# A change to a kernel

A Trainium2 kernel in Tile. Each change is traced through the code before it is run; then its result is given, and at the end why.

## The inputs

From the reference program:

~~~python
D_MODEL = 1024
BATCH = 1
SEQ = 512
DEPTH = 1
D_MIX = D_MODEL
D_NSA = D_MIX // 2
D_CONV = D_MIX - D_NSA
HEAD_DIM = 64
N_HEADS = D_NSA // HEAD_DIM
N_KV = 2
REP = N_HEADS // N_KV
KV_W = N_KV * HEAD_DIM
N_GATES = 3 * N_HEADS
D_IN = D_NSA + 6 * KV_W + N_GATES + 3 * D_CONV
L_CMP = 32
S_CMP = 16
L_SLC = 64
N_SEL = 16
WINDOW = 512
Q_BLOCK = 128
CMP_HIDDEN = 256
CONV_W = 3
D_FF = 2816
N_BUCKETS = 32
MAX_DIST = 128
RMS_EPS = 1e-6
NEG = -1e30
FORCE_BONUS = 1e4
kernel_name = "hybrid_nsa_shortconv_convffn_block"
_drawn_inputs = setup_inputs
def setup_inputs(seed: int = 0) -> dict:
    key = jax.random.key(seed)
    ks = jax.random.split(key, 20)
    def nrm(k, shape, scale):
        return jax.random.normal(k, shape, jnp.float32) * scale
    return {
        'x': nrm(ks[0], (BATCH, SEQ, D_MODEL), 1.0),
        'norm_mix_pre': 1.0 + nrm(ks[1], (DEPTH, D_MODEL), 0.05),
        'norm_mix_post': 1.0 + nrm(ks[2], (DEPTH, D_MODEL), 0.05),
        'norm_ffn_pre': 1.0 + nrm(ks[3], (DEPTH, D_MODEL), 0.05),
        'norm_ffn_post': 1.0 + nrm(ks[4], (DEPTH, D_MODEL), 0.05),
        'w_in': nrm(ks[5], (DEPTH, D_MODEL, D_IN), D_MODEL ** -0.5),
        'pe_cmp_k': nrm(ks[6], (DEPTH, L_CMP, HEAD_DIM), 0.5),
        'pe_cmp_v': nrm(ks[7], (DEPTH, L_CMP, HEAD_DIM), 0.5),
        'w_cmp_k1': nrm(ks[8], (DEPTH, L_CMP * HEAD_DIM, CMP_HIDDEN), (L_CMP * HEAD_DIM) ** -0.5),
        'w_cmp_k2': nrm(ks[9], (DEPTH, CMP_HIDDEN, HEAD_DIM), CMP_HIDDEN ** -0.5),
        'w_cmp_v1': nrm(ks[10], (DEPTH, L_CMP * HEAD_DIM, CMP_HIDDEN), (L_CMP * HEAD_DIM) ** -0.5),
        'w_cmp_v2': nrm(ks[11], (DEPTH, CMP_HIDDEN, HEAD_DIM), CMP_HIDDEN ** -0.5),
        'rel_bias': nrm(ks[12], (N_HEADS, N_BUCKETS), 0.5),
        'conv_mix_w': nrm(ks[13], (DEPTH, CONV_W, D_CONV), CONV_W ** -0.5),
        'w_out': nrm(ks[14], (DEPTH, D_MIX, D_MODEL), D_MIX ** -0.5),
        'w_ffn_up': nrm(ks[15], (DEPTH, D_MODEL, 2 * D_FF), D_MODEL ** -0.5),
        'ffn_conv_w': nrm(ks[16], (DEPTH, CONV_W, 2 * D_FF), CONV_W ** -0.5),
        'w_ffn_down': nrm(ks[17], (DEPTH, D_FF, D_MODEL), D_FF ** -0.5),
    }
def setup_inputs(seed=0):
    import zlib
    import numpy as np
    out = dict(_drawn_inputs(seed))
    spreads = {}
    factors = {'pe_cmp_k': 3.597}
    for name, (base, spread) in spreads.items():
        noise = np.random.default_rng([zlib.crc32(name.encode()), seed]).standard_normal(out[name].shape)
        drawn = base * np.exp(spread * noise) if base else spread * noise
        out[name] = jnp.asarray(drawn.astype(out[name].dtype))
    for name, factor in factors.items():
        out[name] = (out[name] * factor).astype(out[name].dtype)
    return out
~~~

## The kernel

This version passes the check below.

~~~python
import math
from contextlib import ExitStack, nullcontext
import numpy as np
import concourse.bass as bass
import concourse.tile as tile
from concourse import mybir
from concourse._compat import with_exitstack
from concourse.masks import make_identity
F32 = mybir.dt.float32
F32R = mybir.dt.float32r
AF = mybir.ActivationFunctionType
ALU = mybir.AluOpType
AX = mybir.AxisListType
S = 512
D = 1024
P = 128
NT = S // P
KT = D // P
HD = 64
NH = 8
NG = 2
NB = 32
NCMP = 31
DFF = 2816
NF = DFF // P
EPS = 1e-6
BIG = 1e30
ORDER = ("c1 q2:4 h0 q2:4 h1 q3:4 h2 q3:4 h3 g0:4 h4 g0:4 h5 x0:4 h6 x0:4 h7 s b0 "
         "g1 x1 b1 g2 x2 b2 g3 x3 b3")
LOADS = "T0 g w T1 T2 w b T3 T4 T5 w T6 T7", "x0 x1 v x2 x3 s0", "s1"
T_TILES = 20
WARM = 8
def f32(ap):
    return ap.bitcast(F32)
class Stream:
    def __init__(self, tc, nc, raw, ring, items, loads=3, splits=2):
        self.tc, self.nc, self.raw, self.ring, self.items = tc, nc, raw, ring, items
        self.loads, self.splits = loads, splits
        self.raws, self.tiles = [], []
        self.at = 0
        self.early = False
        self.pool_lo = set()
        self.pieces = {}
        self.other = {}
    def _load(self):
        n = len(self.raws)
        src, cols, name = self.items[n][:3]
        t = self.raw.tile([P, 1024], F32, tag="raw", name=f"raw_{name}")
        self.nc.sync.dma_start(t[:, :cols], src)
        self.raws.append(t)
    def _split(self):
        n = len(self.tiles)
        _, cols, name = self.items[n][:3]
        pool, tag, bufs = self.other.get(name, (self.ring, "ring", None))
        t = pool.tile([P, 2, 1024], F32R, tag=tag, bufs=bufs, name=f"w_{name}")
        eng = self.nc.gpsimd if name in self.pool_lo else self.nc.vector
        step = self.pieces.get(name, cols)
        for c in range(0, cols, step):
            cs = slice(c, c + step)
            self.nc.scalar.activation(t[:, 0, cs], self.raws[n][:, cs], AF.Copy)
            eng.tensor_tensor(t[:, 1, cs], self.raws[n][:, cs], f32(t[:, 0, cs]), op=ALU.subtract)
        self.tiles.append(t)
    def ahead(self, splits, loads):
        last = len(self.items)
        while len(self.tiles) < min(self.at + splits, last):
            while len(self.raws) <= len(self.tiles):
                self._load()
            with self.tc.high_priority(30) if self.early else nullcontext():
                self._split()
        while len(self.raws) < min(self.at + loads, last):
            self._load()
    def next(self, ahead=None):
        ahead = self.splits if ahead is None else ahead
        self.ahead(1, 1)
        t = self.tiles[self.at]
        self.at += 1
        self.ahead(ahead, ahead + self.loads)
        return t
@with_exitstack
def block_kernel(ctx: ExitStack, tc: tile.TileContext, a, out):
    nc = tc.nc
    MM = nc.tensor.matmul
    act = nc.scalar.activation
    const = ctx.enter_context(tc.tile_pool(name="const", bufs=1))
    rawp = ctx.enter_context(tc.tile_pool(name="rawp", bufs=3))
    ringp = ctx.enter_context(tc.tile_pool(name="ringp", bufs=4))
    hpool = ctx.enter_context(tc.tile_pool(name="hpool", bufs=1))
    ps = ctx.enter_context(tc.tile_pool(name="ps", bufs=1, space=bass.MemoryType.PSUM))
    dram = ctx.enter_context(tc.tile_pool(name="dram", bufs=1, space=bass.MemoryType.DRAM))
    def bank(tag, bufs, name):
        return ps.tile([P, 512], F32, tag=tag, bufs=bufs, name=name)
    mm_bank = lambda name: bank("mm", 3, name)
    sc_bank = lambda name: bank("sc", 2, name)
    pt_bank = lambda name: bank("pt", 2, name)
    o_bank = lambda name: bank("o", 1, name)
    def split(hi, lo, src):
        act(hi, src, AF.Copy)
        nc.vector.tensor_tensor(lo, src, f32(hi), op=ALU.subtract)
    VK = [0, 2, 5, KT]
    items = [(a["w_v"][:, 280 * VK[n]:280 * VK[n + 1]], 280 * (VK[n + 1] - VK[n]), f"v{n}") for n in range(3)]
    wt = lambda n, name: (a["w_t"][n].rearrange("p k c -> p (k c)"), 1024, name)
    c1 = lambda c: (a["w_c1"][c].rearrange("p l c -> p (l c)"), 1024, f"c1_{c}")
    items += [wt(2, "k0"), wt(3, "k1"), wt(0, "c0"), wt(4, "q0"), wt(5, "q1"), wt(1, "c1")]
    named = {"q2": wt(6, "q2"), "q3": wt(7, "q3")}
    named.update({f"h{c}": c1(c) for c in range(8)})
    named.update({f"{n}{c}": wt(8 + 3 * c + k, f"t{n}{c}") for c in range(4) for k, n in enumerate("gxb")})
    steps = {"s": 1, "q2": 8, "q3": 8, "c1": 8}
    steps.update({f"h{c}": 2 for c in range(8)})
    steps.update({f"{n}{c}": 8 for c in range(4) for n in "gxb"})
    order = []
    for what in ORDER.split():
        name, _, count = what.partition(":")
        order.append((name, int(count) if count else steps[name]))
    assert {n for n, _ in order} == set(steps) and all(sum(c for n, c in order if n == k) == v for k, v in steps.items())
    done_by = lambda names: max(sum(c for _, c in order[:n + 1]) for n, (k, _) in enumerate(order) if k in names)
    PRE1, PRE2, TOTAL = done_by(["q2", "q3", "c1"]), done_by(["s"]), sum(steps.values())
    seen = {"c1"}
    for name, _ in order:
        if name not in seen and name in named:
            items.append(named[name])
            seen.add(name)
    OK = [4, 5, 6, 7, 0, 1, 2, 3]
    items += [(a["w_o"][k * P:(k + 1) * P, :], 1024, f"o{k}") for k in OK]
    UP = [m + h * NF for m in range(NF) for h in range(2)]
    items += [(a["w_u"][m].rearrange("p k c -> p (k c)"), 1024, f"u{m}") for m in UP]
    items += [(a["w_d"][f * P:(f + 1) * P, :], 1024, f"d{f}") for f in range(NF)]
    W = Stream(tc, nc, rawp, ringp, items)
    W.pieces["v0"] = 280
    W.pool_lo |= {f"c1_{c}" for c in range(8)}
    def mm3(dst, wh, wl, xh, xl, first, last):
        MM(dst, wh, xh, start=first, stop=False)
        MM(dst, wh, xl, start=False, stop=False)
        MM(dst, wl, xh, start=False, stop=last)
    opool_cm = tc.tile_pool(name="opool", bufs=2)
    opool = opool_cm.__enter__()
    ph1_cm = tc.tile_pool(name="ph1", bufs=1)
    ph1 = ph1_cm.__enter__()
    def r16(name, dt=F32):
        return ph1.tile([P, 4096], dt, tag="r16", bufs=3, name=name)
    def t2(name):
        return ph1.tile([P, 520], F32, tag="t2", bufs=3, name=name)
    startup = tc.manual_schedule()
    startup.__enter__()
    first = const.tile([P, 1], F32, name="first")
    nc.vector.memset(first, 0.0)
    act(first, first, AF.Exp)
    gT = const.tile([P, KT], F32, name="gT")
    xT = r16("xT").rearrange("p (k s) -> p k s", k=KT)
    xt = r16("xt").rearrange("p (t d) -> p t d", t=NT)
    oh = t2("oh")
    relT = const.tile([NB, NH], F32, name="relT")
    zero = ph1.tile([P, S], F32R, tag="pth", bufs=2, name="zero")
    nc.vector.memset(f32(zero), 0.0)
    wu = mm_bank("wu")
    for n in range(WARM):
        MM(wu, zero[:, :P], zero, start=n == 0, stop=n == WARM - 1)
    vec = t2("vec")
    vbig = ph1.tile([NH, P], F32, tag="gz", bufs=1, name="vbig")
    nc.gpsimd.memset(vbig, BIG)
    vd = dram.tile([NH, 640], F32, name="vd")
    vrows = [dram.tile([P, 4 * 640], F32, name=f"vrows{n}") for n in range(2)]
    def load(what):
        if what == "w":
            W.ahead(0, len(W.raws) + 1)
        elif what == "g":
            nc.sync.dma_start(gT, a["g_mix_pre"])
        elif what == "b":
            nc.sync.dma_start(oh[:NB, :S], a["onehot"])
            nc.sync.dma_start(relT, a["relT"])
        elif what == "v":
            nc.sync.dma_start(vd[:, :S], vec[:NH, :S])
            nc.sync.dma_start(vd[:, S:], vbig)
        elif what[0] == "s":
            n = int(what[1])
            nc.sync.dma_start(vrows[n], bass.AP(tensor=vd.tensor, offset=vd.offset + n * 4 * 640,
                                                ap=[[0, P], [1, 4 * 640]]))
        elif what[0] == "T":
            k = int(what[1])
            nc.sync.dma_start(xT[:, k, :], a["xT"][k * P:(k + 1) * P, :])
        else:
            t = int(what[1])
            nc.sync.dma_start(xt[:, t, :], a["x"][t * P:(t + 1) * P, :])
    for what in LOADS[0].split():
        load(what)
    mhalf = const.tile([P, 1], F32, name="mhalf")
    nc.gpsimd.memset(mhalf, -0.5)
    ident = const.tile([P, P], F32, name="ident")
    make_identity(nc, ident)
    zc = [ph1.tile([P, NH, 32], F32, name=f"zc{n}") for n in range(2)]
    bd = ph1.tile([P, 2, 4, P], F32R, name="bd")
    for z in zc:
        nc.gpsimd.memset(z, 0.0)
    nc.gpsimd.memset(f32(bd), 0.0)
    G = const.tile([P, NT, 24], F32, name="G")
    KC = const.tile([P, 2, NG, 32], F32R, name="KC")
    VC = const.tile([P, NG, 2, HD], F32R, name="VC")
    def rstd_of(ss, name):
        r = const.tile([P, 1], F32, tag="rstd", bufs=4, name=name)
        nc.gpsimd.tensor_scalar(r, ss[:, 0:1], ss[:, 1:2], EPS, op0=ALU.add, op1=ALU.add)
        nc.gpsimd.tensor_tensor(r, r, mhalf, op=ALU.pow)
        return r
    def stat(name):
        return const.tile([P, 2], F32, tag="stat", bufs=8, name=name)
    hT = hpool.tile([P, 2, KT, S], F32R, name="hT", tag="hT")
    def transposed(dst, t, src, name):
        for q in range(2):
            tr = pt_bank(f"tr_{name}_{t}_{q}")
            for k in range(4):
                nc.tensor.transpose(tr[:, k * P:(k + 1) * P],
                                    src[:, (4 * q + k) * P:(4 * q + k + 1) * P], ident)
            ks, tok = slice(4 * q, 4 * q + 4), slice(t * P, (t + 1) * P)
            split(dst[:, 0, ks, tok], dst[:, 1, ks, tok], tr.rearrange("p (k c) -> p k c", k=4))
    V2 = ph1.tile([P, NT, 2, NG, 2, HD], F32R, name="V2")
    R = const.tile([P, 2, NT], F32, name="R")
    Rb = ph1.tile([P, S], F32, name="Rb")
    ones = ph1.tile([P, P], F32, tag="ptl", bufs=2, name="ones")
    nc.gpsimd.memset(ones, 1.0)
    pvs = [o_bank("pv0"), sc_bank("pv1"), sc_bank("pv2"), pt_bank("pv3")]
    wv = []
    for k in range(KT):
        act(hT[:, 0, k, :], xT[:, k, :], AF.Copy, scale=gT[:, k:k + 1])
        nc.vector.scalar_tensor_tensor(hT[:, 1, k, :], xT[:, k, :], gT[:, k:k + 1], f32(hT[:, 0, k, :]),
                                       op0=ALU.mult, op1=ALU.subtract)
        if k == 1:
            pb = mm_bank("pb")
            MM(pb[:NH, :], relT, oh[:NB, :S], start=True, stop=True)
        if k == 3:
            act(vec[:NH, :S], pb[:NH, :], AF.Copy, scale=-1.0)
            for what in LOADS[1].split():
                load(what)
        if k == 6:
            W.ahead(1, 1)
        if k in VK:
            wv.append(W.next(0))
        w, kk = wv[-1], k - VK[len(wv) - 1]
        mv = w[:, :, kk * 280:kk * 280 + 280]
        for t in range(NT):
            pv, tok = pvs[t][:, :280], slice(t * P, (t + 1) * P)
            MM(pv, hT[:, 0, k, tok], mv[:, 0], start=k == 0, stop=False)
            MM(pv, hT[:, 1, k, tok], mv[:, 0], start=False, stop=False)
            MM(pv, hT[:, 0, k, tok], mv[:, 1], start=False, stop=k == KT - 1)
    dgs = ph1.tile([P, S], F32, tag="pth", bufs=2, name="dgs")
    for what in LOADS[2].split():
        load(what)
    def square1(t):
        ss = stat(f"ss_{t}")
        act(xt[:, t, :], xt[:, t, :], AF.Square, scale=1.0 / 32.0, accum_out=ss[:, 0:1])
        nc.gpsimd.tensor_scalar(ss[:, 0:1], ss[:, 0:1], 1.0, EPS, op0=ALU.mult, op1=ALU.add)
        nc.gpsimd.tensor_tensor(R[:, 0, t:t + 1], ss[:, 0:1], mhalf, op=ALU.pow)
        nc.vector.tensor_scalar(dgs[:, t * P:(t + 1) * P], ident, R[:, 0, t:t + 1], None, op0=ALU.mult)
    def proj_steps(p, w, k0=0, k1=KT):
        for k in range(k0, k1):
            c = slice(k * P, (k + 1) * P)
            mm3(p, w[:, 0, c], w[:, 1, c], hT[:, 0, k, :], hT[:, 1, k, :], k == 0, k == KT - 1)
            yield
    def proj(name, ahead=None):
        p = mm_bank(f"pp_{name}")
        for _ in proj_steps(p, W.next(ahead)):
            pass
        return p
    W.ahead(2, 3)
    for t in range(NT):
        square1(t)
    W.ahead(3, 3)
    pk = [proj("k0", 0), proj("k1", 0)]
    pc0 = pt_bank("pp_c0")
    wq = W.next(0)
    W.ahead(1, 2)
    for _ in proj_steps(pc0, wq, 0, 3):
        pass
    prb = mm_bank("prb")
    MM(prb, ones, dgs, start=True, stop=True)
    act(Rb, prb, AF.Copy)
    for _ in proj_steps(pc0, wq, 3, KT):
        pass
    nc.vector.tensor_scalar(R[:, 1], R[:, 0], -1.0, None, op0=ALU.mult)
    U = r16("U").rearrange("p (h u) -> p h u", h=NH)
    for n, v in enumerate(vrows):
        nc.sync.dma_start(U[:, 4 * n:4 * n + 4, :], bass.AP(tensor=v.tensor, offset=v.offset + P - 1,
                                                            ap=[[4 * 640 - 1, P], [640, 4], [1, S]]))
    def v_out(t):
        pv = pvs[t]
        r = R[:, 0, t:t + 1]
        src = pv[:, :256].rearrange("p (b d) -> p b d", d=HD)
        v2 = V2[:, t].rearrange("p b g s d -> p (b g) s d")
        act(v2[:, :, 0, :], src, AF.Copy, scale=r)
        nc.vector.scalar_tensor_tensor(v2[:, :, 1, :], src, r, f32(v2[:, :, 0, :]), op0=ALU.mult, op1=ALU.subtract)
        e = const.tile([P, 24], F32, tag="ge", bufs=2, name=f"ge_{t}")
        act(e, pv[:, 256:280], AF.Exp, scale=R[:, 1, t:t + 1])
        nc.vector.tensor_scalar(e, e, 1.0, None, op0=ALU.add)
        nc.vector.reciprocal(G[:, t, :], e)
    startup.__exit__(None, None, None)
    convw = const.tile([P, 4, 3], F32, name="convw")
    ffnw = const.tile([P, 2 * NF, 3], F32, name="ffnw")
    peT = const.tile([P, 2, 16], F32, name="peT")
    nc.sync.dma_start(peT, a["pe"])
    nc.sync.dma_start(convw, a["conv_w"])
    nc.sync.dma_start(ffnw, a["ffn_w"])
    rmask = const.tile([P, 1], F32, name="rmask")
    nc.gpsimd.memset(rmask, 1.0)
    nc.gpsimd.memset(rmask[:NCMP], 0.0)
    def normed(p, name):
        t = t2(name)[:, :S]
        nc.vector.tensor_tensor(t, p, Rb, op=ALU.mult)
        return t
    KK = r16("KK", F32R).rearrange("p (g s j b c) -> p g s j b c", g=NG, s=2, j=NT, b=2)
    for b in range(2):
        t = normed(pk[b], f"kt{b}")
        for g in range(NG):
            own = slice(g * HD, (g + 1) * HD)
            oth = slice((1 - g) * HD, (2 - g) * HD)
            src = t[own, :].rearrange("p (j c) -> p j c", j=NT)
            split(KK[own, g, 0, :, b, :], KK[own, g, 1, :, b, :], src)
            nc.sync.dma_start(f32(KK[oth, g, :, :, b, :]), f32(KK[own, g, :, :, b, :]))
    for t in range(NT):
        v_out(t)
    Q2 = r16("Q2", F32R).rearrange("p (h t) -> p h t", h=NH)
    def queries(qa, p):
        p = normed(p, f"qt{qa}")
        for e in range(2):
            own = slice(e * HD, (e + 1) * HD)
            oth = slice((1 - e) * HD, (2 - e) * HD)
            h = 2 * qa + e
            act(Q2[own, h, :], p[own, :], AF.Copy, scale=-0.125)
            nc.vector.scalar_tensor_tensor(Q2[oth, h, :], p[own, :], -0.125, f32(Q2[own, h, :]),
                                           op0=ALU.mult, op1=ALU.subtract)
    X = opool.tile([P, 16, 2, 2, NG, 32], F32R, tag="o16", name="X")
    nc.vector.memset(f32(X[:, :, :, :, :, NCMP:]), 0.0)
    def blocks(kv, p):
        p = normed(p, f"ct{kv}")
        for lh in range(2):
            x32 = ph1.tile([P, 8, NG, 32], F32, tag="t2", bufs=3, name=f"x32_{kv}_{lh}")
            for lp in range(2):
                for g in range(NG):
                    src = p[g * HD:(g + 1) * HD, :]
                    v = bass.AP(tensor=src.tensor, offset=src.offset + lp + 16 * lh,
                                ap=[src.ap[0], [2, 8], [16, NCMP]])
                    pev = peT[lp * HD:(lp + 1) * HD, kv, lh * 8:lh * 8 + 8]
                    nc.vector.tensor_tensor(
                        x32[lp * HD:(lp + 1) * HD, :, g, :NCMP], v,
                        pev[:, :, None].to_broadcast([HD, 8, NCMP]), op=ALU.add)
            ls = slice(lh * 8, lh * 8 + 8)
            split(X[:, ls, kv, 0, :, :NCMP], X[:, ls, kv, 1, :, :NCMP], x32[:, :, :, :NCMP])
    blocks(0, pc0)
    for qa in range(2):
        queries(qa, proj(f"q{qa}"))
    phs = {}
    def hidden_steps(c):
        if c == 0:
            phs[0] = mm_bank("ph")
        w = W.next()
        for l in range(2):
            l2 = 2 * c + l
            for kv in range(2):
                xs = X[:, l2, kv].rearrange("p s g n -> p (s g n)")
                for s in range(2):
                    cc = slice(l * 512 + kv * 256, l * 512 + kv * 256 + 256)
                    MM(phs[0][:, kv * 256:kv * 256 + 256], xs, w[:, s, cc],
                       start=l2 == 0 and kv == 0 and s == 0, stop=l2 == 15 and kv == 1 and s == 1)
            yield
    def second_layer():
        w2 = ph1.tile([P, 2, 2, HD], F32, tag="gz", bufs=1, name="w2")
        nc.sync.dma_start(w2, a["w_c2"])
        ph = phs[0]
        g1 = t2("g1")
        act(g1[:HD, :S], ph[HD:, :], AF.Copy)
        nc.vector.tensor_tensor(g1[:HD, :S], ph[:HD, :], g1[:HD, :S], op=ALU.add)
        act(g1[:HD, :S], g1[:HD, :S], AF.Gelu_apprx_tanh)
        pg = pt_bank("pg")
        for n in range(4):
            nc.tensor.transpose(pg[:, n * HD:(n + 1) * HD], g1[:HD, n * P:(n + 1) * P], ident[:HD, :HD])
        GT = ph1.tile([P, 2, HD], F32, tag="t2", bufs=3, name="GT")
        GV = ph1.tile([P, 2, NG, 4, 32], F32, tag="t2", bufs=3, name="GV")
        pgv = pg[:, :256].rearrange("p (v f c) -> p v f c", v=2, f=2)
        nc.vector.tensor_copy(GT, pgv[:, 0])
        for g in range(NG):
            nc.vector.tensor_copy(GV[:, :, g], pgv[:, 1, :, None, 32 * g:32 * g + 32].to_broadcast([P, 2, 4, 32]))
        pc = pt_bank("pc")
        for hf in range(2):
            MM(pc[:HD, :HD], w2[:, hf, 0, :], GT[:, hf, :], start=hf == 0, stop=hf == 1)
        split(KC[:HD, 0], KC[:HD, 1], pc[:HD, :HD].rearrange("p (g n) -> p g n", g=NG))
        nc.sync.dma_start(f32(KC[HD:]), f32(KC[:HD]))
        for g in range(NG):
            pvc = pt_bank(f"pvc{g}")
            for hf in range(2):
                MM(pvc[:, :HD], GV[:, hf, g].rearrange("p r n -> p (r n)"), w2[:, hf, 1, :],
                   start=hf == 0, stop=hf == 1)
            split(VC[:, g, 0, :], VC[:, g, 1, :], pvc[:, :HD])
    def c1_steps():
        p = mm_bank("pp_c1")
        yield from proj_steps(p, W.next())
        blocks(1, p)
    def q_steps(qa):
        p = mm_bank(f"pp_q{qa}")
        yield from proj_steps(p, W.next())
        queries(qa, p)
    def s_steps():
        second_layer()
        yield
    oTc = opool.tile([P, 2, 4, S], F32R, tag="o16", name="oTc")
    oTn = opool.tile([P, 2, 4, S], F32R, tag="o16", name="oTn")
    cz, ct = {}, {}
    def g_steps(c):
        p = mm_bank(f"pcg{c}")
        yield from proj_steps(p, W.next())
        z = cz[c] = t2(f"cz{c}")
        nc.vector.tensor_tensor(z[:, 2:S + 2], p, Rb, op=ALU.mult)
        nc.gpsimd.memset(z[:, :2], 0.0)
    def x_steps(c):
        p = mm_bank(f"pxt{c}")
        yield from proj_steps(p, W.next())
        z = cz[c]
        nc.vector.tensor_tensor(z[:, 2:S + 2], p, z[:, 2:S + 2], op=ALU.mult)
        nc.gpsimd.tensor_tensor(z[:, 2:S + 2], z[:, 2:S + 2], Rb, op=ALU.mult)
        t = ct[c] = t2(f"ct{c}")[:, :S]
        nc.gpsimd.tensor_scalar(t, z[:, 2:S + 2], convw[:, c, 2:3], 1.0, op0=ALU.mult, op1=ALU.mult)
        for tap in (1, 0):
            nc.vector.scalar_tensor_tensor(t, z[:, tap:S + tap], convw[:, c, tap:tap + 1], t,
                                           op0=ALU.mult, op1=ALU.add)
        nc.gpsimd.tensor_tensor(t, t, Rb, op=ALU.mult)
    def b_steps(c):
        p = mm_bank(f"pbg{c}")
        yield from proj_steps(p, W.next())
        nc.vector.tensor_tensor(ct[c], p, ct[c], op=ALU.mult)
        split(oTc[:, 0, c, :], oTc[:, 1, c, :], ct[c])
    kinds = {"q": q_steps, "h": hidden_steps, "g": g_steps, "x": x_steps, "b": b_steps}
    def work():
        live = {}
        for name, count in order:
            if name not in live:
                live[name] = (c1_steps() if name == "c1" else s_steps() if name == "s"
                              else kinds[name[0]](int(name[1:])))
            left[name] = left.get(name, steps[name]) - count
            for _ in range(count):
                next(live[name])
                yield
            if not left[name]:
                next(live[name], None)
    left = {}
    filler = work()
    def fill(n):
        for _ in range(n):
            next(filler, None)
    zs, pcs = {}, {}
    def compressed_scores(i):
        pcs[i] = sc_bank(f"pcs{i}")
        pcv = pcs[i].rearrange("p (h s n) -> p h s n", h=NH, s=2)
        for h in range(NH):
            MM(pcv[:, h], Q2[:, h, i * P:(i + 1) * P], KC[:, :, h // 4, :],
               start=True, stop=True)
    def compressed_softmax(i):
        nv = 8 * i + 7
        z = zs[i] = zc[i % 2]
        if i < 2:
            nc.gpsimd.memset(z[:, :, nv:], 0.0)
        pcv = pcs[i].rearrange("p (h s n) -> p h s n", h=NH, s=2)
        zv = z[:, :, :nv]
        u0 = 384 - P * i + 31
        uv = U[:, :, u0:u0 + 16 * (nv - 1) + 1:16]
        nc.vector.tensor_tensor(zv, pcv[:, :, 0, :nv], uv, op=ALU.add)
        nc.vector.tensor_tensor(zv, pcv[:, :, 1, :nv], zv, op=ALU.add)
        m = const.tile([P, NH], F32, tag="cm", bufs=2, name=f"cm{i}")
        nc.vector.tensor_reduce(m, zv, axis=AX.X, op=ALU.min)
        nc.vector.tensor_tensor(zv, zv, m[:, :, None].to_broadcast([P, NH, nv]), op=ALU.subtract)
        act(zv, zv, AF.Exp, scale=-1.0)
        sm = const.tile([P, NH], F32, tag="csm", bufs=2, name=f"csm{i}")
        nc.vector.tensor_reduce(sm, zv, axis=AX.X, op=ALU.add)
        nc.vector.reciprocal(sm, sm)
        gv = G[:, i, :].rearrange("p (h b) -> p h b", b=3)[:, :, 0]
        nc.vector.tensor_tensor(sm, sm, gv, op=ALU.mult)
        if i == 0:
            nc.vector.tensor_scalar(sm, sm, rmask, None, op0=ALU.mult)
        nc.vector.tensor_tensor(zv, zv, sm[:, :, None].to_broadcast([P, NH, nv]), op=ALU.mult)
    class Part:
        def __init__(self, i, g, bs):
            self.i, self.g, self.bs, self.n = i, g, bs, f"{i}{g}{bs[0]}"
            self.p, self.nk = {}, P * (i + 1)
            nb = len(bs)
            self.sums = const.tile([P, 4, nb], F32, tag=f"sums{nb}", bufs=2, name=f"sums{self.n}")
            self.mins = const.tile([P, 4, nb], F32, tag=f"mins{nb}", bufs=2, name=f"mins{self.n}")
        def score(self, r):
            i, g, nk = self.i, self.g, self.nk
            h = 4 * g + r
            q = Q2[:, h, i * P:(i + 1) * P]
            sc = sc_bank(f"sc{self.n}{r}")
            p = self.p[r] = ph1.tile([P, S], F32, tag="P", bufs=8, name=f"P{self.n}{r}")
            n = nk * len(self.bs)
            for s in range(2):
                k = KK[:, g, s, :i + 1, self.bs[0], :] if i else KK[:, g, s, 0].rearrange("p b c -> p (b c)")
                MM(sc[:, :n], q, k, start=s == 0, stop=s == 1)
            for b in range(len(self.bs)):
                v = p[:, b * nk:(b + 1) * nk]
                m = self.mins[:, r, b:b + 1]
                nc.vector.tensor_tensor_reduce(v, sc[:, b * nk:(b + 1) * nk], U[:, h, 384 - P * i:S], 1.0, 3e38,
                                               ALU.add, ALU.min, m)
                act(v, v, AF.Exp, bias=m, scale=-1.0, accum_out=self.sums[:, r, b:b + 1])
        def scale(self, r0=0, r1=4):
            i, g, nk, bs = self.i, self.g, self.nk, self.bs
            sums = self.sums[:, r0:r1]
            nc.vector.reciprocal(sums, sums)
            gv = G[:, i, 12 * g:12 * g + 12].rearrange("p (r b) -> p r b", b=3)
            nc.vector.tensor_tensor(sums, sums, gv[:, r0:r1, 1 + bs[0]:2 + bs[-1]], op=ALU.mult)
            for r in range(r0, r1):
                for b in range(len(bs)):
                    v = self.p[r][:, b * nk:(b + 1) * nk]
                    if r == 0:
                        nc.gpsimd.tensor_scalar(v, v, self.sums[:, r, b:b + 1], 1.0, op0=ALU.mult, op1=ALU.mult)
                    else:
                        act(v, v, AF.Copy, scale=self.sums[:, r, b:b + 1])
        def chunks(self):
            return [(b, j) for b in range(len(self.bs)) for j in range(self.i + 1)]
        def turn(self, b, j):
            tr = pt_bank(f"tr{self.n}{b}{j}")
            c0 = b * self.nk + j * P
            for r in range(4):
                nc.tensor.transpose(tr[:, r * P:(r + 1) * P], self.p[r][:, c0:c0 + P], ident)
            pth = ph1.tile([P, S], F32R, tag="pth", bufs=2, name=f"pth{self.n}{b}{j}")
            ptl = ph1.tile([P, S], F32R, tag="ptl", bufs=2, name=f"ptl{self.n}{b}{j}")
            split(pth, ptl, tr)
            return pth, ptl
        def pv(self, o, b, j, pt, first):
            v = V2[:, j, self.bs[b], self.g].rearrange("p s d -> p (s d)")
            MM(o, v, pt[0], start=first, stop=False)
            MM(o, v, pt[1], start=False, stop=False)
    def compressed_turn(i, g):
        tr = pt_bank(f"trc{i}{g}")
        nc.tensor.transpose(tr[:, :P], zs[i][:, 4 * g:4 * g + 4, :].rearrange("p r n -> p (r n)"), ident)
        if i == 0:
            for r in range(4):
                rows = slice(32 * r, 32 * r + 32)
                split(bd[rows, 0, r, :], bd[rows, 1, r, :], tr[rows, :P])
            return
        zt = ph1.tile([P, 2, P], F32R, tag="gz", bufs=1, name=f"zt{i}{g}")
        split(zt[:, 0, :], zt[:, 1, :], tr[:, :P])
        for r in range(4):
            rows = slice(32 * r, 32 * r + 32)
            nc.sync.dma_start(f32(bd[rows, :, r, :]), f32(zt[rows]))
    def compressed_pv(o, g):
        vc = VC[:, g].rearrange("p s d -> p (s d)")
        for s in range(2):
            MM(o, vc, bd[:, s].rearrange("p r c -> p (r c)"), start=False, stop=s == 1)
    def finish(o, i, g):
        tok = slice(i * P, (i + 1) * P)
        t = t2(f"olo{i}{g}")
        act(t[:HD, :S], o[HD:, :], AF.Copy)
        ov = o[:HD, :].rearrange("p (k e c) -> p k e c", e=2, c=P)
        tv = t[:HD, :S].rearrange("p (k e c) -> p k e c", e=2, c=P)
        f = ph1.tile([P, 2, P], F32, tag="gz", bufs=1, name=f"fin{i}{g}")
        for e in range(2):
            nc.vector.tensor_tensor(f[e * HD:(e + 1) * HD], ov[:, :, e, :], tv[:, :, e, :], op=ALU.add)
        split(oTn[:, 0, 2 * g:2 * g + 2, tok], oTn[:, 1, 2 * g:2 * g + 2, tok], f)
    parts = []
    for i in range(NT - 1, -1, -1):
        for g in range(NG):
            parts += [(i, g, (0, 1))] if i == 0 else [(i, g, (0,)), (i, g, (1,))]
    nsteps = len(parts)
    W.early = True
    cur = Part(*parts[0])
    for r in range(4):
        cur.score(r)
        if r % 2:
            cur.scale(r - 1, r + 1)
    o = None
    done = 0
    for n, (i, g, bs) in enumerate(parts):
        nxt = Part(*parts[n + 1]) if n + 1 < nsteps else None
        first, last = bs[0] == 0, bs[-1] == 1
        if n < 2:
            want = (PRE1, PRE2)[n]
        else:
            want = PRE2 + int((TOTAL - PRE2) * ((n - 1) / (nsteps - 2)) ** 1.3)
        inner = int((want - done) * 0.6) if n != 1 else 0
        fill(want - done - inner)
        done = want
        if n == 1:
            compressed_scores(i)
            compressed_softmax(i)
        if first:
            o = o_bank(f"o{i}{g}")
        if last and g == 1 and i:
            compressed_scores(i - 1)
            compressed_softmax(i - 1)
        todo = cur.chunks()
        pend = None
        for m in range(max(4, len(todo))):
            share = inner * (m + 1) // 4 - inner * m // 4 if m < 4 else 0
            if nxt and m < 4:
                nxt.score(m)
                fill(share // 2)
                share -= share // 2
                if m % 2:
                    nxt.scale(m - 1, m + 1)
            pt = None
            if m < len(todo):
                pt = cur.turn(*todo[m])
                if m == 0 and (first if n > 1 else last):
                    compressed_turn(i, g)
            fill(share)
            if pend:
                cur.pv(o, *pend, first and pend[:2] == todo[0])
            pend = (*todo[m], pt) if pt else None
        if pend:
            cur.pv(o, *pend, first and pend[:2] == todo[0])
        if last:
            compressed_pv(o, g)
            finish(o, i, g)
        cur = nxt
    fill(1000)
    ph1_cm.__exit__(None, None, None)
    late = ctx.enter_context(tc.tile_pool(name="late", bufs=1, reuse_waits="tile", side="right"))
    x1 = late.tile([P, NT, D], F32, name="x1")
    h2T = hpool.tile([P, 2, KT, S], F32R, tag="hT", name="h2T")
    LAST_O, LAST = 5, 3
    def token_major(w_tiles, ys, acts, on_half, on_tile, order):
        for t in range(NT):
            for hf in range(2):
                for w, k in zip(w_tiles, order):
                    one(ys[t, hf], acts, w, k, t, hf, False, k == order[-1])
                on_half(t, hf)
            on_tile(t)
    def one(y, acts, w, k, t, hf, first, last):
        oh_, ol_ = acts(k, t)
        cs = slice(hf * 512, (hf + 1) * 512)
        MM(y, oh_, w[:, 0, cs], start=first, stop=False)
        MM(y, ol_, w[:, 0, cs], start=False, stop=False)
        MM(y, oh_, w[:, 1, cs], start=False, stop=last)
    with tc.tile_pool(name="ph2", bufs=1, reuse_waits="tile") as ph2:
        g1t = ph2.tile([P, D], F32, name="g1t")
        g2t = ph2.tile([P, D], F32, name="g2t")
        nc.sync.dma_start(g1t, a["g_mix_post"].broadcast_to([P, D]))
        nc.sync.dma_start(g2t, a["g_ffn_pre"].broadcast_to([P, D]))
        nc.sync.dma_start(x1, a["x"].rearrange("(t p) d -> p t d", p=P))
        for k in OK[-LAST_O:]:
            W.other[f"o{k}"] = (ph2, "wl", LAST_O)
        def oacts(k, t):
            o_ = oTn if k < 4 else oTc
            tok = slice(t * P, (t + 1) * P)
            return o_[:, 0, k % 4, tok], o_[:, 1, k % 4, tok]
        banks = {(0, 0): pt_bank, (0, 1): pt_bank, (1, 0): mm_bank, (1, 1): mm_bank,
                 (2, 0): mm_bank, (2, 1): o_bank, (3, 0): sc_bank, (3, 1): sc_bank}
        sweep = [(1, 0), (1, 1), (2, 0), (3, 0), (3, 1), (0, 0), (0, 1), (2, 1)]
        ys = {th: banks[th](f"y{th[0]}{th[1]}") for th in sweep}
        for n, k in enumerate(OK[:-LAST_O]):
            w = W.next()
            for th in sweep:
                one(ys[th], oacts, w, k, *th, n == 0, False)
        ssq, tts = {}, {}
        def half_done(t, hf):
            if hf == 0:
                ssq[t] = stat(f"ssy{t}")
                tts[t] = ph2.tile([P, D], F32, tag="tt", bufs=3, name=f"tt{t}")
            cs = slice(hf * 512, (hf + 1) * 512)
            junk = ph2.tile([P, S], F32, tag="junk", bufs=2, name=f"jk{t}{hf}")
            act(junk, ys[t, hf], AF.Square, scale=1.0 / 32.0, accum_out=ssq[t][:, hf:hf + 1])
            nc.vector.tensor_tensor(tts[t][:, cs], ys[t, hf], g1t[:, cs], op=ALU.mult)
            if hf == 0 and t >= 2:
                transposed(h2T, t - 2, tts[t - 2], "h2")
        def tile_done(t):
            r = rstd_of(ssq[t], f"rsy{t}")
            s2 = stat(f"ss2_{t}")
            for hf in range(2):
                cs = slice(hf * 512, (hf + 1) * 512)
                nc.vector.scalar_tensor_tensor(x1[:, t, cs], tts[t][:, cs], r, x1[:, t, cs],
                                               op0=ALU.mult, op1=ALU.add)
                act(tts[t][:, cs], x1[:, t, cs], AF.Square, scale=1.0 / 32.0, accum_out=s2[:, hf:hf + 1])
            r = rstd_of(s2, f"rs2_{t}")
            nc.vector.scalar_tensor_tensor(tts[t], x1[:, t, :], r, g2t, op0=ALU.mult, op1=ALU.mult)
        W.ahead(LAST_O + 2, LAST_O + 3)
        wl = [W.next(2) for _ in range(LAST_O)]
        token_major(wl, ys, oacts, half_done, tile_done, OK[-LAST_O:])
        def up_mm(pu, w, cols):
            for k in range(KT):
                c = slice(k * P, (k + 1) * P)
                mm3(pu[:, cols], w[:, 0, c], w[:, 1, c], h2T[:, 0, k, cols], h2T[:, 1, k, cols],
                    k == 0, k == KT - 1)
        early = []
        W.ahead(3, 6)
        for n in range(4):
            w = W.next(max(3 - n, 1))
            pu = (mm_bank if n < 3 else o_bank)(f"pu{n}")
            up_mm(pu, w, slice(0, 256))
            early.append((w, pu))
            if n in (1, 2):
                transposed(h2T, n + 1, tts[n + 1], "h2")
        for w, pu in early:
            up_mm(pu, w, slice(256, 512))
    opool_cm.__exit__(None, None, None)
    ph3 = ctx.enter_context(tc.tile_pool(name="ph3", bufs=1, reuse_waits="tile"))
    aT = ph3.tile([P, NF, 2, S], F32R, name="aT")
    def cv(name):
        return ph3.tile([P, S], F32, tag="cv", bufs=6, name=name)
    def up_conv(m, pu):
        t = cv(f"cv{m}")
        act(t, pu, AF.Copy, scale=ffnw[:, m, 2:3])
        nc.vector.scalar_tensor_tensor(t[:, 1:], pu[:, :S - 1], ffnw[:, m, 1:2], t[:, 1:], op0=ALU.mult, op1=ALU.add)
        nc.vector.scalar_tensor_tensor(t[:, 2:], pu[:, :S - 2], ffnw[:, m, 0:1], t[:, 2:], op0=ALU.mult, op1=ALU.add)
        return t
    ts = {}
    for n, m in enumerate(UP):
        if n < len(early):
            pu = early[n][1]
        else:
            w = W.next()
            pu = mm_bank(f"pu{n}")
            up_mm(pu, w, slice(0, S))
        ts[m] = up_conv(m, pu)
        if m >= NF:
            f = m - NF
            tg, tu = ts[f], ts[m]
            act(tg, tg, AF.Gelu_apprx_tanh)
            nc.vector.tensor_tensor(tg, tg, tu, op=ALU.mult)
            split(aT[:, f, 0, :], aT[:, f, 1, :], tg)
    def dacts(f, t):
        tok = slice(t * P, (t + 1) * P)
        return aT[:, f, 0, tok], aT[:, f, 1, tok]
    banks = {(0, 0): pt_bank, (0, 1): pt_bank, (1, 0): o_bank, (1, 1): sc_bank,
             (2, 0): sc_bank, (2, 1): mm_bank, (3, 0): mm_bank, (3, 1): mm_bank}
    ys = {th: banks[th](f"z{th[0]}{th[1]}") for th in banks}
    for f in range(NF - LAST):
        w = W.next()
        for th in banks:
            one(ys[th], dacts, w, f, *th, f == 0, False)
    gpo = ph3.tile([P, D], F32, name="gpo")
    nc.sync.dma_start(gpo, a["g_ffn_post"].broadcast_to([P, D]))
    fin = {}
    def half_done(t, hf):
        if hf == 0:
            fin[t] = stat(f"ssz{t}")
        junk, tt = cv(f"jz{t}{hf}"), cv(f"tz{t}{hf}")
        act(junk, ys[t, hf], AF.Square, scale=1.0 / 32.0, accum_out=fin[t][:, hf:hf + 1])
        nc.vector.tensor_tensor(tt, ys[t, hf], gpo[:, hf * 512:(hf + 1) * 512], op=ALU.mult)
        fin[t, hf] = tt
    def tile_done(t):
        r = rstd_of(fin[t], f"rsz{t}")
        for hf in range(2):
            cs = slice(hf * 512, (hf + 1) * 512)
            nc.vector.scalar_tensor_tensor(fin[t, hf], fin[t, hf], r, x1[:, t, cs], op0=ALU.mult, op1=ALU.add)
            nc.sync.dma_start(out[t * P:(t + 1) * P, cs], fin[t, hf])
    wl = [W.next(1) for _ in range(LAST)]
    token_major(wl, ys, dacts, half_done, tile_done, list(range(NF - LAST, NF)))
def _bucket_onehot():
    d = np.arange(S)
    df = np.maximum(d, 1).astype(np.float32)
    large = 16 + (np.log(df / np.float32(16)) / np.float32(math.log(8.0)) * np.float32(16)).astype(np.int32)
    bucket = np.where(d < 16, d, np.minimum(large, NB - 1))
    m = np.zeros((NB, S), np.float32)
    m[bucket, S - 1 - d] = 1.0
    return m
def _layout(i):
    w = i["w_in"][0]
    def cols(c0, n=P):
        return w[:, c0:c0 + n].reshape(KT, P, n).transpose(1, 0, 2)
    order = [512, 640, 768, 1024] + [P * q for q in range(4)]
    for c in range(4):
        order += [1816 + P * c, 2328 + P * c, 1304 + P * c]
    w_v = np.concatenate([cols(896), cols(1152, 152)], axis=2).reshape(P, KT * 280)
    c1 = np.stack([i["w_cmp_k1"][0].reshape(16, P, 256), i["w_cmp_v1"][0].reshape(16, P, 256)], axis=2)
    c2 = np.stack([i["w_cmp_k2"][0].reshape(2, P, HD), i["w_cmp_v2"][0].reshape(2, P, HD)], axis=2)
    pe = np.stack([i["pe_cmp_k"][0].reshape(16, P).T, i["pe_cmp_v"][0].reshape(16, P).T], axis=1)
    arrays = {
        "x": i["x"][0],
        "xT": i["x"][0].T,
        "g_mix_pre": i["norm_mix_pre"][0].reshape(KT, P).T, "g_mix_post": i["norm_mix_post"],
        "g_ffn_pre": i["norm_ffn_pre"], "g_ffn_post": i["norm_ffn_post"],
        "w_t": np.stack([cols(c) for c in order]),
        "w_v": w_v,
        "w_c1": c1.reshape(8, 2, P, 512).transpose(0, 2, 1, 3),
        "w_c2": c2.transpose(1, 0, 2, 3),
        "pe": pe,
        "relT": i["rel_bias"].T,
        "onehot": _bucket_onehot(),
        "conv_w": i["conv_mix_w"][0].reshape(3, 4, P).transpose(2, 1, 0),
        "ffn_w": i["ffn_conv_w"][0].reshape(3, 2 * NF, P).transpose(2, 1, 0),
        "w_o": i["w_out"][0],
        "w_u": i["w_ffn_up"][0].reshape(KT, P, 2 * NF, P).transpose(2, 1, 0, 3),
        "w_d": i["w_ffn_down"][0],
    }
    return {k: np.ascontiguousarray(v) for k, v in arrays.items()}
def kernel(**inputs):
    import concourse.bacc as bacc
    from concourse.bass_utils import run_bass_kernel_spmd
    arrays = _layout({k: np.asarray(v) for k, v in inputs.items()})
    nc = bacc.Bacc("TRN2", target_bir_lowering=False, num_devices=1)
    a = {k: nc.dram_tensor(f"in_{k}", v.shape, mybir.dt.from_np(v.dtype), kind="ExternalInput").ap()
         for k, v in arrays.items()}
    out = nc.dram_tensor("out_0", (S, D), F32, kind="ExternalOutput").ap()
    with tile.TileContext(nc) as tc:
        block_kernel(tc, a, out)
    r = run_bass_kernel_spmd(nc, [{f"in_{k}": v for k, v in arrays.items()}], core_ids=[0])
    return r.results[0]["out_0"].reshape(1, S, D)
~~~

## The check

Each version is built for the chip and then run in the instruction-level simulator with its race detector on. The run must end, and the outputs must be finite and agree with the reference within bounds. A version can fail by a data race, a semaphore race, a deadlock, NaN or inf, wrong values, a read of memory that it has not written, or a refusal by the build. The simulator fills memory that was never written with NaN and refuses most reads of bytes that still belong to an earlier tile. Tile gives a tile its slot at its first write; tiles of one tag take their slots in the order in which the code first writes them, while other ready work may be reordered; a deadlock over slots is found when the kernel is built.

## Change 1, to the kernel above

~~~diff
--- before.py
+++ after.py
@@ -23,6 +23,8 @@
 NCMP = 31
 DFF = 2816
 NF = DFF // P
+NJ = NF // 2
+DJ = [list(range(j, min(j + 2, NJ))) for j in range(0, NJ, 2)]
 EPS = 1e-6
 BIG = 1e30
 ORDER = ("c1 q2:4 h0 q2:4 h1 q3:4 h2 q3:4 h3 g0:4 h4 g0:4 h5 x0:4 h6 x0:4 h7 s b0 "
@@ -42,17 +44,28 @@
         self.pool_lo = set()
         self.pieces = {}
         self.other = {}
+        self.made = {}
     def _load(self):
         n = len(self.raws)
         src, cols, name = self.items[n][:3]
         t = self.raw.tile([P, 1024], F32, tag="raw", name=f"raw_{name}")
-        self.nc.sync.dma_start(t[:, :cols], src)
+        if isinstance(src, list):
+            for at, part in src:
+                self.nc.sync.dma_start(t[:, at:at + 512], part)
+        else:
+            self.nc.sync.dma_start(t[:, :cols], src)
         self.raws.append(t)
     def _split(self):
         n = len(self.tiles)
         _, cols, name = self.items[n][:3]
         pool, tag, bufs = self.other.get(name, (self.ring, "ring", None))
         t = pool.tile([P, 2, 1024], F32R, tag=tag, bufs=bufs, name=f"w_{name}")
+        if name in self.made:
+            for cs, src in self.made[name](self.raws[n]):
+                self.nc.scalar.activation(t[:, 0, cs], src, AF.Copy)
+                self.nc.vector.tensor_tensor(t[:, 1, cs], src, f32(t[:, 0, cs]), op=ALU.subtract)
+            self.tiles.append(t)
+            return
         eng = self.nc.gpsimd if name in self.pool_lo else self.nc.vector
         step = self.pieces.get(name, cols)
         for c in range(0, cols, step):
@@ -123,7 +136,11 @@
     items += [(a["w_o"][k * P:(k + 1) * P, :], 1024, f"o{k}") for k in OK]
     UP = [m + h * NF for m in range(NF) for h in range(2)]
     items += [(a["w_u"][m].rearrange("p k c -> p (k c)"), 1024, f"u{m}") for m in UP]
-    items += [(a["w_d"][f * P:(f + 1) * P, :], 1024, f"d{f}") for f in range(NF)]
+    wd = lambda f, n: a["w_d"][f * P:(f + 1) * P, n * 512:(n + 1) * 512]
+    items += [(a["w_d"][2 * j * P:(2 * j + 1) * P, :], 1024, f"da{j}") for j in range(NJ)]
+    items += [([(0, wd(2 * j + 1, 1)), (512, wd(2 * j, 1))], 1024, f"db{j}") for j in range(NJ)]
+    items += [([(0, wd(2 * j + 1, 0))], 1024, f"dc{j}") for j in range(NJ)]
+    items += [([(512 * n, wd(2 * j + 1, 1)) for n, j in enumerate(js)], 512 * len(js), f"dd{js[0]}") for js in DJ]
     W = Stream(tc, nc, rawp, ringp, items)
     W.pieces["v0"] = 280
     W.pool_lo |= {f"c1_{c}" for c in range(8)}
@@ -686,7 +703,11 @@
             up_mm(pu, w, slice(256, 512))
     opool_cm.__exit__(None, None, None)
     ph3 = ctx.enter_context(tc.tile_pool(name="ph3", bufs=1, reuse_waits="tile"))
-    aT = ph3.tile([P, NF, 2, S], F32R, name="aT")
+    sb = ph3.tile([P, NJ, 2, 256], F32, name="sb")
+    sc_ = ph3.tile([P, NJ, 2, 256], F32, name="sc")
+    def acts_tile(name):
+        return ph3.tile([P, 2, 2, 256], F32R, tag="ah", bufs=NJ, name=name)
+    ah = {}
     def cv(name):
         return ph3.tile([P, S], F32, tag="cv", bufs=6, name=name)
     def up_conv(m, pu):
@@ -708,27 +729,103 @@
             f = m - NF
             tg, tu = ts[f], ts[m]
             act(tg, tg, AF.Gelu_apprx_tanh)
-            nc.vector.tensor_tensor(tg, tg, tu, op=ALU.mult)
-            split(aT[:, f, 0, :], aT[:, f, 1, :], tg)
-    def dacts(f, t):
-        tok = slice(t * P, (t + 1) * P)
-        return aT[:, f, 0, tok], aT[:, f, 1, tok]
-    banks = {(0, 0): pt_bank, (0, 1): pt_bank, (1, 0): o_bank, (1, 1): sc_bank,
-             (2, 0): sc_bank, (2, 1): mm_bank, (3, 0): mm_bank, (3, 1): mm_bank}
-    ys = {th: banks[th](f"z{th[0]}{th[1]}") for th in banks}
-    for f in range(NF - LAST):
-        w = W.next()
-        for th in banks:
-            one(ys[th], dacts, w, f, *th, f == 0, False)
+            jj = f // 2
+            if f % 2 == 0:
+                nc.vector.tensor_tensor(tg, tg, tu, op=ALU.mult)
+                even = tg.rearrange("p (m c) -> p m c", m=2)
+                nc.gpsimd.tensor_tensor(sb[:, jj, 0], even[:, 0], even[:, 1], op=ALU.subtract)
+            else:
+                odd = sc_[:, jj]
+                nc.vector.tensor_tensor(odd.rearrange("p m c -> p (m c)"), tg, tu, op=ALU.mult)
+                nc.gpsimd.tensor_tensor(even[:, 1], even[:, 1], odd[:, 1], op=ALU.add)
+                nc.gpsimd.tensor_tensor(sb[:, jj, 1], even[:, 1], even[:, 0], op=ALU.subtract)
+                t = ah["a", jj] = acts_tile(f"aa{jj}")
+                split(t[:, 0], t[:, 1], even)
+    tres = hpool.tile([P, 16, 512], F32, tag="hT", name="tres")
+    spare = [tres[:, 12 + n] for n in range(4)]
+    lo_, hi_ = slice(0, 512), slice(512, 1024)
+    def made_a(j):
+        def f(raw):
+            nc.gpsimd.tensor_tensor(tres[:, j], raw[:, hi_], raw[:, lo_], op=ALU.subtract)
+            return (lo_, raw[:, lo_]), (hi_, tres[:, j])
+        return f
+    def made_b(j):
+        def f(raw):
+            nc.gpsimd.tensor_tensor(raw[:, hi_], raw[:, lo_], raw[:, hi_], op=ALU.subtract)
+            nc.gpsimd.tensor_tensor(tres[:, j], raw[:, lo_], tres[:, j], op=ALU.subtract)
+            return (lo_, raw[:, hi_]), (hi_, tres[:, j])
+        return f
+    def made_c(j):
+        def f(raw):
+            nc.gpsimd.tensor_tensor(tres[:, j], raw[:, lo_], tres[:, j], op=ALU.subtract)
+            return (lo_, raw[:, lo_]), (hi_, tres[:, j])
+        return f
+    for j in range(NJ):
+        W.made[f"da{j}"], W.made[f"db{j}"], W.made[f"dc{j}"] = made_a(j), made_b(j), made_c(j)
+    def acts_ready(ph, j):
+        if ph == "a" or (ph, j) in ah:
+            return
+        t = ah[ph, j] = acts_tile(f"a{ph}{j}")
+        if ph == "d":
+            js = DJ[j]
+            n = slice(0, len(js))
+            split(t[:, 0, n], t[:, 1, n], sb[:, js[0]:js[-1] + 1, 1])
+        else:
+            src = sb if ph == "b" else sc_
+            split(t[:, 0], t[:, 1], src[:, j])
+            if ph == "b":
+                nc.gpsimd.tensor_tensor(sb[:, j, 1], sc_[:, j, 0], sb[:, j, 1], op=ALU.subtract)
+    bx = [pt_bank(f"zx{m}") for m in range(2)]
+    by = [sc_bank(f"zy{m}") for m in range(2)]
+    bw = [mm_bank(f"zw{m}") for m in range(2)]
+    bz = [mm_bank("zz0"), o_bank("zz1")]
+    def prod(bk, m, t, x, n, first, last):
+        cs = slice(n * 512, (n + 1) * 512)
+        tok = slice(m * P, (m + 1) * P)
+        MM(bk[m], x[:, 0, n, tok], t[:, 0, cs], start=first, stop=False, skip_group_check=True)
+        MM(bk[m], x[:, 1, n, tok], t[:, 0, cs], start=False, stop=False, skip_group_check=True)
+        MM(bk[m], x[:, 0, n, tok], t[:, 1, cs], start=False, stop=last, skip_group_check=True)
+    def phase(ph, banks, opens, skew):
+        tiles = []
+        def second(j):
+            for m in range(2):
+                prod(banks[1], m, tiles[j], ah[ph, j], 1, opens[1] and j == 0, j == NJ - 1)
+        for j in range(NJ):
+            w = W.next()
+            acts_ready(ph, j)
+            tiles.append(w)
+            for m in range(2):
+                prod(banks[0], m, w, ah[ph, j], 0, opens[0] and j == 0, j == NJ - 1)
+            if j == skew:
+                for i in range(skew):
+                    second(i)
+            if j >= skew:
+                second(j)
+            nxt = {"a": "b", "b": "c", "c": "d"}[ph]
+            if j + 1 < NJ:
+                acts_ready(ph, j + 1)
+            elif ph != "c":
+                acts_ready(nxt, 0)
     gpo = ph3.tile([P, D], F32, name="gpo")
     nc.sync.dma_start(gpo, a["g_ffn_post"].broadcast_to([P, D]))
+    phase("a", (bx, by), (True, True), 2)
+    c1, c57, c2 = [], [], []
+    for m in range(2):
+        c1.append(spare[m])
+        act(c1[m], bx[m], AF.Copy)
+    for m in range(2):
+        c57.append(spare[2 + m])
+        act(c57[m], by[m], AF.Copy)
+    phase("b", (bw, bx), (True, False), 1)
     fin = {}
-    def half_done(t, hf):
-        if hf == 0:
+    def half_done(t, hf, y, other):
+        if t not in fin:
             fin[t] = stat(f"ssz{t}")
-        junk, tt = cv(f"jz{t}{hf}"), cv(f"tz{t}{hf}")
-        act(junk, ys[t, hf], AF.Square, scale=1.0 / 32.0, accum_out=fin[t][:, hf:hf + 1])
-        nc.vector.tensor_tensor(tt, ys[t, hf], gpo[:, hf * 512:(hf + 1) * 512], op=ALU.mult)
+        cs = slice(hf * 512, (hf + 1) * 512)
+        tt, junk = cv(f"tz{t}{hf}"), cv(f"jz{t}{hf}")
+        nc.vector.tensor_tensor(tt, y, other, op=ALU.add)
+        act(junk, tt, AF.Square, scale=1.0 / 32.0, accum_out=fin[t][:, hf:hf + 1])
+        nc.vector.tensor_tensor(tt, tt, gpo[:, cs], op=ALU.mult)
         fin[t, hf] = tt
     def tile_done(t):
         r = rstd_of(fin[t], f"rsz{t}")
@@ -736,8 +833,47 @@
             cs = slice(hf * 512, (hf + 1) * 512)
             nc.vector.scalar_tensor_tensor(fin[t, hf], fin[t, hf], r, x1[:, t, cs], op0=ALU.mult, op1=ALU.add)
             nc.sync.dma_start(out[t * P:(t + 1) * P, cs], fin[t, hf])
-    wl = [W.next(1) for _ in range(LAST)]
-    token_major(wl, ys, dacts, half_done, tile_done, list(range(NF - LAST, NF)))
+    for m in range(2):
+        nc.vector.tensor_tensor(c57[m], bw[m], c57[m], op=ALU.add)
+    for m in range(2):
+        c2.append(cv(f"c2{m}"))
+        act(c2[m], bx[m], AF.Copy)
+        nc.vector.tensor_tensor(c57[m], bx[m], c57[m], op=ALU.add)
+    phase("c", (bz, bw), (True, False), 1)
+    tail = len(DJ) - 2
+    tiles = []
+    for n, js in enumerate(DJ):
+        w = W.next(2)
+        tiles.append(w)
+        acts_ready("d", n)
+        if n + 1 < len(DJ):
+            acts_ready("d", n + 1)
+        if n < tail:
+            for m in range(2):
+                for i in range(len(js)):
+                    prod(by, m, w, ah["d", n], i, False, False)
+        if n == 0:
+            for m in range(2):
+                t = 2 + m
+                fin[t] = stat(f"ssz{t}")
+                half_done(t, 0, bw[m], c2[m])
+        if n == 1:
+            for m in range(2):
+                t = 2 + m
+                tt, junk = cv(f"tz{t}1"), cv(f"jz{t}1")
+                act(junk, c57[m], AF.Square, scale=1.0 / 32.0, accum_out=fin[t][:, 1:2])
+                nc.vector.tensor_tensor(tt, c57[m], gpo[:, 512:], op=ALU.mult)
+                fin[t, 1] = tt
+                tile_done(t)
+        if n == 2:
+            for m in range(2):
+                half_done(m, 0, bz[m], c1[m])
+    for m in range(2):
+        for n in range(tail, len(DJ)):
+            for i in range(len(DJ[n])):
+                prod(by, m, tiles[n], ah["d", n], i, False, n == len(DJ) - 1 and i == len(DJ[n]) - 1)
+        half_done(m, 1, by[m], c2[m])
+        tile_done(m)
 def _bucket_onehot():
     d = np.arange(S)
     df = np.maximum(d, 1).astype(np.float32)
~~~

### Trace

1. The hunks, in order.
   - Constants: NJ = 11; DJ = [0,1], [2,3], [4,5], [6,7], [8,9], [10].
   - `Stream`: a `made` dict, list sources in `_load`, and a `made` branch in `_split`.
   - Items: d0..d21 become da0..10, db0..10, dc0..10 and six dd items.
   - ph3: `aT` gives way to `sb`, `sc_` and tag `ah` with 11 slots.
   - Up loop: its gelu tail forms sums and differences of blocks.
   - After the loop: `tres` (tag `hT`), the `made_*` closures, `acts_ready`, eight named banks, `prod` and `phase`.
   - Tail: phases a, b, c, then d, with outputs combined through `spare` and `cv` tiles.

2. Algebra. Take A11/A21 as the even-f token halves, A12/A22 as the odd-f halves, B11/B12 as row block 2j and B21/B22 as row block 2j+1.
   - Activations: `sb[:, jj, 0]` = A11−A21 = S3, `even[:, 1]` = A21+A22 = S1, `sb[:, jj, 1]` = S1−A11 = S2. After phase b, `sb[:, j, 1]` = A12−S2 = S4.
   - Weights as intended: a is (B11, T1 = B12−B11). b is (T3 = B22−B12, T2 = B22−T1). c is (B21, B21−T2). d is B22.
   - Banks: bx = P1 then P1+P6. by = P5 then P5+P3. bw = P7, then P7 minus A22·(T2−B21). bz = A12·B21.
   - Outputs: C11 = bz+c1, C12 = by+c2, C21 = bw+c2, C22 = c57 = P5+P7+P1+P6. These are the correct seven-product sums, so the plan is sound if every operand holds what its closure intends.

3. PSUM.
   - Tags: pt holds zx0 and zx1, sc holds zy0 and zy1, mm holds zw0, zw1 and zz0, and o holds zz1. All counts match bufs 2, 2, 3 and 1.
   - Each bank's first matmul has `start=True`, for instance `opens[0] and j == 0`. Phase b continues bx with start False. By the Trainium skill's PSUM page, written bits stay set until another first matmul clears them, and engine reads do not change them. Nothing else starts a group in these banks, so the continuation adds. This closes.

4. Space. `sb` and `sc_` are 11·2·256·4 = 22528 bytes each, and `ah` is 11·4096 = 45056. The sum is 90112, equal to the old `aT` at 22·2·512·4. `tres` is 16·512·4 = 32768, and h2T is 2·8·512·4 = 32768. No growth comes from these.

5. Ragged end. dd10 has cols 512, so `_split` fills only columns 0:512, and `prod` runs only i = 0. `ah["d",5]` fills only `[:, 0:1]` from `sb[:, 10:11, 1]`, shape [P,1,256] on both sides. dc loads only raw 0:512, and `made_c` reads only `raw[:, lo_]`. All closed.

6. Does each da item go through `made_a`? `_split` decides when it is called: `if name in self.made:`. The dict starts as `self.made = {}`. It is filled by `W.made[f"da{j}"], ... = made_a(j), ...`, placed after the up loop. The up loop still calls `w = W.next()`, which uses `self.splits` = 2 and runs `self.ahead(ahead, ahead + self.loads)` after `self.at += 1`.
   - n = 42: `at` then points to the last u item. The loop `len(self.tiles) < self.at + 2` splits the last u and da0.
   - n = 43: `at` points to da0, so da1 is split too.
   - At both moments `made` is empty, so da0 and da1 take the default path.

7. Consequence for da0 and da1. The default path copies the whole raw tile: columns 512:1024 hold B12, not B12−B11. P5 is therefore wrong for j = 0 and 1. The closures `made_a(0)` and `made_a(1)` never run, so `tres[:, 0]` and `tres[:, 1]` are not written by them. Does any other line write them? `spare` covers indices 12 to 15. `made_b` and `made_c` write `tres[:, j]`, but each reads it in the same instruction. None fills 0 or 1 beforehand.

8. When is `tres[:, 0]` first read?
   - Phase a, j = 0: `W.next()` sets `at` one past da0 and splits da2 through `made_a(2)`, which writes `tres[:, 2]`. That is the first write of `tres`, so it takes the `hT` slot after h2T's readers.
   - Phase a, j = 5: da7 is split, writing `tres[:, 7]`.
   - Phase a, j = 9: `at` is da0+10, the splits reach db0, and `made_b(0)` runs `tensor_tensor(tres[:, j], raw[:, lo_], tres[:, j], op=ALU.subtract)` with j = 0.
   - That read covers bytes 0..2047 of the slot, last written as part of h2T. No `tres` write precedes it. At phase a, j = 10, db1 does the same for `tres[:, 1]`. The scheduler cannot supply a missing producer, so this happens on every schedule.

9. Ring of 4. Phase a holds da0..da2 at j = 2 while the split of da4 wants a fifth tile. da0's remaining matmuls are issued at `if j == skew`. They need only weights, aa tiles and banks that are already made, so PE can release da0 while that split waits. Phases b and c have skew 1, so they hold fewer tiles. No cycle is seen.

10. `ah` slots. ab0 is the twelfth tile and reuses an aa slot. Its split is traced after all of phase a's matmuls, and those do not depend on it. Closed.

11. `cv` slots. c20, c21, tz20, jz20, tz30 and jz30 make six. The jz tiles end at their Square, so tz21 and jz21 can follow. At the end c20, c21, tz00, tz10, tz01 and jz01 again make six. Closed.

12. Engines. The new GpSimd operands are all in SBUF (`sb`, `sc_`, `even`, `raw`, `tres`). PSUM is read by ScalarE and VectorE only: `act(c1[m], bx[m], AF.Copy)` and `tensor_tensor(c57[m], bw[m], c57[m])`, each with one PSUM input. This agrees with the Trainium skill's PSUM access rules.

13. Weighing. Two faults share one cause, the late registration of `made`. One is wrong P5 terms for j = 0 and 1, visible only in an output compared at the end. The other is the read of `tres[:, 0]`, which no `tres` write covers and which still holds h2T's data. It occurs during phase a, before any output exists. The simulator refuses such a read, so it should be met first. If it were let through, the values would be wrong instead.

Verdict before the run: it reads memory that it has not written, or goes out of bounds (chance of passing: 3 in 100).

### Result

The version read memory that it had not written, or went out of bounds.

~~~text
RuntimeError: Attempt to read data for sbuf tensor tres_4503 (id: 527) accessed memory that's potentially conflicting with
  - h2T_2409 (line 629, id: 335)
~~~

## Trying a fix

Steps 6 to 8 found this: the refused `tres_4503` read is `made_b(0)` taking `tres[:, 0]`, whose bytes still belong to `h2T_2409`. The repair must keep da0 and da1 unsplit until `W.made` is filled; capping the up loop's lookahead at the last u item does so.

~~~diff
--- before.py
+++ after.py
@@ -722,5 +722,5 @@
             pu = early[n][1]
         else:
-            w = W.next()
+            w = W.next(min(2, len(UP) - 1 - n))
             pu = mm_bank(f"pu{n}")
             up_mm(pu, w, slice(0, S))
~~~

At n = 42 the lookahead is 1 and at n = 43 it is 0, so the loop splits only u items. Phase a then splits da0 to da2 through `made_a`, which writes `tres[:, 0]` and `tres[:, 1]` and corrects P5. Space and slot counts stay the same, and every `tres` write follows the last `h2T` read in the code. The remaining risk is a later fault or a rounding bound that the stopped run never reached. Chance of passing: 86 in 100.

The patched version passed the check.

The pass confirms the late `W.made` as the cause, and the patch mends both da0 and da1, their P5 terms included, though the patched version was not run on a chip. It cures the fault: `made_a` now writes `tres[:, 0]` and `tres[:, 1]` before `made_b` reads them. Given up is the place of the splits of da0 and da1 inside the up loop: they are now written after its last matmuls. Their loads still run ahead. No other printed place needs the same mend.

## Why change 1 failed

The rule comes from the stated check: the simulator refuses most reads of bytes that still belong to an earlier tile, and a slot reused under one tag brings no contents of its own. Before the change `_split` looked up no handler, so splitting the down-projection items early, inside the up loop, was harmless. By the code a chip would compute wrong values: stale h2T data enters T2, and B12 stands in for B12−B11.

The trace in hindsight. Step 6 decided it by comparing the time of registration with the look-ahead of two splits, and step 8 followed it to the first read. The order of the splits in step 8 holds when recounted. One detail of step 6 is false: at n = 42 the loop splits da0 alone, since the last u item was already split at n = 41. The conclusion of step 6 does not rest on it.

The second fault, the unsubtracted upper half in step 7, has the same cause and is gone from the patched version, where both items go through `made_a`. The trace's clearing of the banks, the ring and the `ah` and `cv` slots is supported in the simulator by the pass. That the values would be wrong if the read were let through was not run.

To carry over. When a prefetching stream looks up a per-item handler at call time, count the look-ahead of the preceding loop and check that the handler, and the tile it writes, exist before the first item that needs them is processed.
